# A change to a kernel

A Trainium2 kernel in raw Bass. Each change is traced through the code before it is run; then its result is given, and at the end why.

## The inputs

From the reference program:

~~~python
D_MODEL = 1024
BATCH = 1
SEQ = 256
DEPTH = 1
DEC_BATCH = 8
DEC_SEQ = 4
PAST_LEN = 2048
PAGE_SIZE = 128
CHUNK = 128
A_GROUPS = 8
A_WIDTH = D_MODEL
A_GROUP_DIM = A_WIDTH // A_GROUPS
CONV_CH = D_MODEL
CONV_WIDTH = 31
N_EXPERTS = 32
TOP_K = 4
D_EXPERT = D_MODEL
SWIGLU_LIMIT = 7.0
SWIGLU_ALPHA = 1.702
EXPERT_BLOCK = 128
EPS = 1e-5
PROJ_COLS = 2 * A_WIDTH + 2 * CONV_CH + 2 * D_MODEL
kernel_name = "gated_chunk_gmlp_conformer_moe_step"
_drawn_inputs = setup_inputs
def setup_inputs(seed: int = 0) -> dict:
    key = jax.random.key(seed)
    ks = iter(jax.random.split(key, 40))
    def nrm(shape, scale):
        return jax.random.normal(next(ks), shape, jnp.float32) * scale
    L, D, E, F = DEPTH, D_MODEL, N_EXPERTS, D_EXPERT
    return {
        "x_prompt": nrm((BATCH, SEQ, D), 1.0),
        "x_sample": nrm((DEC_BATCH, DEC_SEQ, D), 1.0),
        "cache_conv": nrm((L, DEC_BATCH, CONV_WIDTH - 1, CONV_CH), 0.5),
        "norm_mix_g": 1.0 + nrm((L, D), 0.02),
        "w_in": nrm((L, D, PROJ_COLS), D ** -0.5),
        "ln_v_g": 1.0 + nrm((L, A_WIDTH), 0.02),
        "ln_v_b": nrm((L, A_WIDTH), 0.02),
        "w_spatial": nrm((L, A_GROUPS, CHUNK, CHUNK), CHUNK ** -0.5),
        "b_spatial": 1.0 + nrm((L, A_GROUPS, CHUNK), 0.02),
        "w_branch_a": nrm((L, A_WIDTH, D), A_WIDTH ** -0.5),
        "conv_w": nrm((L, CONV_WIDTH, CONV_CH), CONV_WIDTH ** -0.5),
        "conv_b": nrm((L, CONV_CH), 0.02),
        "ln_conv_g": 1.0 + nrm((L, CONV_CH), 0.02),
        "ln_conv_b": nrm((L, CONV_CH), 0.02),
        "w_branch_b": nrm((L, CONV_CH, D), CONV_CH ** -0.5),
        "b_branch_b": nrm((L, D), 0.02),
        "b_gate_a": nrm((L, D), 0.02),
        "b_gate_b": nrm((L, D), 0.02),
        "w_out": nrm((L, D, D), D ** -0.5),
        "norm_ffn_g": 1.0 + nrm((L, D), 0.02),
        "w_router": nrm((L, D, E), D ** -0.5),
        "b_router": nrm((L, E), 0.01),
        "w_up": nrm((L, E, D, 2 * F), D ** -0.5),
        "b_up": nrm((L, E, 2 * F), 0.02),
        "w_down": nrm((L, E, F, D), F ** -0.5),
        "b_down": nrm((L, E, D), 0.02),
        "norm_final_g": 1.0 + nrm((D,), 0.02),
    }
def setup_inputs(seed=0):
    import zlib
    import numpy as np
    out = dict(_drawn_inputs(seed))
    spreads = {}
    factors = {'b_gate_a': 3.257, 'b_up': 5.465, 'b_down': 6.231, 'norm_final_g': 2.784}
    for name, (base, spread) in spreads.items():
        noise = np.random.default_rng([zlib.crc32(name.encode()), seed]).standard_normal(out[name].shape)
        drawn = base * np.exp(spread * noise) if base else spread * noise
        out[name] = __import__('jax').numpy.asarray(drawn.astype(out[name].dtype))
    for name, factor in factors.items():
        out[name] = (out[name] * factor).astype(out[name].dtype)
    return out
~~~

## The kernel

This version passes the check below. Parts that the changes do not touch are left out, as marked.

~~~python
import concourse.bass as bass
from concourse import mybir
from contextlib import ExitStack
F32 = mybir.dt.float32
I32 = mybir.dt.int32
ALU = mybir.AluOpType
ACT = mybir.ActivationFunctionType
AX = mybir.AxisListType
P = 128
D = 1024
KC = D // P
SEQ = 256
DB, DS = 8, 4
NS = DB * DS
T = SEQ + NS
NT = 3
ROWS = [P, P, NS]
W = 31
HIST = W - 1
SEG = HIST + DS
CB = HIST + SEQ + DB * SEG
G = 8
NE = 32
TOPK = 4
BLK = NE
QN = P // BLK
MAX_ROUNDS = -(-T // BLK)
MAX_ITEMS = NE + (T * TOPK) // BLK
COLUMN_MAX = MAX_ROUNDS * NE - 1
ROUND_BITS = 15 * NE
SLOTS = 12
SLOT = 2048
UP_SLOTS = 8
DOWN_SLOTS = SLOTS - UP_SLOTS
MIX_BLOCKS = 36
FILLS = MIX_BLOCKS // SLOTS
EPS = 1e-5
LIMIT = 7.0
ALPHA = 1.702
ABSENT = 4096.0
SENTINEL = 3.0e38
def token_slices(tt):
    return slice(tt * P, tt * P + ROWS[tt])
# ... lines 44 to 56 left out
def hybrid_layer(nc, a, out):
    with ExitStack() as ctx:
        def sb(name, shape, dt=F32):
            return ctx.enter_context(nc.sbuf_tensor(name, shape, dt))
        def sem(name):
            return ctx.enter_context(nc.semaphore(name))
        ring = sb("ring", [P, SLOTS, SLOT])
        xt = sb("xt", [P, NT, D])
        stage = sb("stage", [P, NT, D])
        hT = sb("hT", [P, KC, T])
        ident = sb("ident", [P, P])
        mean_w = sb("mean_w", [P, P])
        ones = sb("ones", [P, P])
# ... lines 70 to 78 left out
        WT = sb("WT", [P, G, P])
        WS = sb("WS", [NS, G, NS])
# ... lines 81 to 90 left out
        items = sb("items", [1, P], I32)
# ... lines 92 to 94 left out
        R1 = sb("R1", [P, KC * T])
# ... lines 96 to 98 left out
        def view(t, c):
            return t[:, :].rearrange("p (c t) -> p c t", c=c)
# ... lines 101 to 117 left out
        regs = {"big": big, "R1": R1, "R2": R2, "R4": R4}
        def carve(region, n, rows=P):
            lo = pos[region]
            pos[region] = lo + n
            assert pos[region] <= regs[region].shape[1]
            return regs[region][0:rows, lo:lo + n]
        xT = carve("big", KC * BLK).rearrange("p (k t) -> p k t", k=KC)
        raw, lin = carve("big", 512), carve("big", 512)
        xg, sg, gs = (carve("big", 256) for _ in range(3))
        actT = carve("R1", 256).rearrange("p (c q t) -> p c q t", c=4, q=2)
        out_sb = carve("R1", 512)
        sel = carve("R1", NT * BLK).rearrange("p (t j) -> p t j", t=NT)
        comb = carve("R1", NT * P).rearrange("p (t q j) -> p t q j", t=NT, q=QN)
        lg = carve("R1", NT * NE).rearrange("p (t e) -> p t e", t=NT)
        combT = carve("R2", NT * P)
# ... lines 133 to 136 left out
        mask = carve("R4", NT * NE).rearrange("p (t e) -> p t e", t=NT)
        gates = carve("R4", NT * NE).rearrange("p (t e) -> p t e", t=NT)
        rankm = carve("R4", NT * NE).rearrange("p (t e) -> p t e", t=NT)
        need = carve("R4", (MAX_ROUNDS - 1) * NE).rearrange("p (r e) -> p r e", e=NE)
        ends_a, ends_b, started, begins = (carve("R4", NE) for _ in range(4))
        item_expert, item_begin, item_column = (carve("R4", 1) for _ in range(3))
        fing = R3[:, 0:D]
        bank = [ctx.enter_context(nc.psum_tensor(f"bank{i}", [P, 512], F32)) for i in range(8)]
        UP, TB, Y2, Y3, XB, DN, Y0, Y1 = bank
        row_banks = ((Y0, Y1), (Y2, Y3), (Y0, Y1))
        tail_banks = ((Y0, Y1), (Y2, Y3), (UP, XB))
        slot_full = [sem(f"slot_full{k}") for k in range(SLOTS)]
        vec_in, cw_in, cache_in, wsp_in, bup_in, lnv_in, wr_in = (
            sem(n) for n in ("vec_in", "cw_in", "cache_in", "wsp_in", "bup_in", "lnv_in", "wr_in"))
        x_in = [sem(f"x_in{tt}") for tt in range(NT)]
        bdown_in, fing_in = sem("bdown_in"), sem("fing_in")
# ... lines 153 to 171 left out
        sp_ready, sp_evac = sem("sp_ready"), sem("sp_evac")
        yb_ready, yb_evac = sem("yb_ready"), sem("yb_evac")
        ya_ready, ya_evac = sem("ya_ready"), sem("ya_evac")
# ... lines 175 to 180 left out
        listed, list_turned = sem("listed"), sem("list_turned")
        logits_ready, shifted, exped, routed = (
            sem(n) for n in ("logits_ready", "shifted", "exped", "routed"))
        rank_ready, gT_ready, items_known = sem("rank_ready"), sem("gT_ready"), sem("items_known")
# ... lines 185 to 187 left out
        g1_ready, u1_ready, sig_ready, gs_ready, act_ready = (
            sem(n) for n in ("g1_ready", "u1_ready", "sig_ready", "gs_ready", "act_ready"))
        comb_ready, combT_turned, combT_ready = sem("comb_ready"), sem("combT_turned"), sem("combT_ready")
        pads_ready, out_ready, combined, y_added = (
            sem(n) for n in ("pads_ready", "out_ready", "combined", "y_added"))
        squared3, y_ready = sem("squared3"), sem("y_ready")
        dve_step, act_step = sem("dve_step"), sem("act_step")
        NORM_MIX, GATE_A, GATE_B, B_B, CONV_B, LNC_G, LNC_B, NORM_FFN = range(8)
        vec_names = ["norm_mix_g", "b_gate_a", "b_gate_b", "b_branch_b", "conv_b", "ln_conv_g",
                     "ln_conv_b", "norm_ffn_g"]
        def col(v, c):
            return cols[:, v, c:c + 1]
        def make_link(eng, s):
            n = [0]
            def link(ins, base=None):
                n[0] += 1
                ins.then_inc(s, 1)
                eng.wait_ge(s, n[0] if base is None else base + n[0])
            link.count = n
            return link
        def mix_block_used(n):
            if n < 8:
                return c_proj, 2 * n + 2
            if n < 24:
                return proj, 2 * (n - 8) + 2
            return (yb_ready, ya_ready, mo_ready)[(n - 24) // 4], 2 * (n % 4) + 2
        dev_inv = prod[:].rearrange("p b t k -> p (b t k)")[:, 0:T]
        def root(dst, src, scale):
            nc.scalar.activation(dst, src, ACT.Sqrt, bias=eps_col[0:src.shape[0], :], scale=scale
                                 ).then_inc(rooted, 1)
        def load_root_table():
            nc.scalar.activation(ss[:, 15:16], eps_col[:], ACT.Sqrt, bias=eps_col[:], scale=1.0)
        def copy_v(act, c):
            b = bank[4 + c % 2]
            act.wait_ge(v_transposed, c + 1)
            nc.scalar.copy(stage[:, 0:2, c * P:(c + 1) * P], b[:, 0:2 * P].rearrange("p (t d) -> p t d", t=2)
                           ).then_inc(v_rows, 1)
            nc.scalar.copy(stage[0:NS, 2, c * P:(c + 1) * P], b[0:NS, 2 * P:3 * P]).then_inc(v_rows, 1)
        def add_output(dve, banks, tt):
            r = ROWS[tt]
            for h in range(2):
                dst = xt[0:r, tt, h * 512:(h + 1) * 512]
                ins = nc.vector.tensor_tensor(dst, dst, banks[h][0:r, :], ALU.add)
            ins.then_inc(y_added, 1)
        def turn_v(pe, tr, c):
            pe.wait_ge(act_evac, c + 1)
            if c >= 2:
                pe.wait_ge(v_rows, 2 * (c - 1))
            for tt in range(NT):
                ins = tr(bank[4 + c % 2][0:ROWS[tt], tt * P:(tt + 1) * P], tmpc[:, c % 2, token_slices(tt)])
            ins.then_inc(v_transposed, 1)
        def turn_mixed(pe, tr, c):
            pe.wait_ge(mo_evac, c + 1)
            if c >= 4:
                pe.wait_ge(x2_ready, c - 3)
            for tt in range(NT):
                ins = tr(bank[4 + c % 4][0:ROWS[tt], tt * P:(tt + 1) * P], tmpc[:, c % 2, token_slices(tt)])
            ins.then_inc(mo_transposed, 1)
        block = ctx.enter_context(nc.Block())
        @block.sync
        def _(sp):
            def load(dst, src, done):
                sp.dma_start(dst, src).then_inc(done, 16)
            def load_block(n):
                if n >= SLOTS:
                    sp.wait_ge(*mix_block_used(n - SLOTS))
                load(ring[:, n % SLOTS, :].rearrange("p (k n) -> p k n", k=KC),
                     mix_block_source(n, a["w_in"], a["w_branch_a"], a["w_branch_b"], a["w_out"]),
                     slot_full[n % SLOTS])
# ... lines 257 to 279 left out
            def load_slot(e, k):
                if k < UP_SLOTS:
                    src = a["w_up"][0, bass.ds(e, 1), k * P:(k + 1) * P, :].rearrange("e p n -> (e p) n")
                    dst = ring[:, k, :]
                else:
                    j = k - UP_SLOTS
                    src = a["w_down"][0, bass.ds(e, 1), j * 256:(j + 1) * 256, :].rearrange(
                        "e (h p) n -> p (e h) n", p=P)
                    dst = ring[:, k, :].rearrange("p (h n) -> p h n", h=2)
                sp.dma_start(dst, src).then_inc(slot_full[k], 16)
# ... lines 290 to 311 left out
        def _(pool):
            nc.gpsimd.memset(cprompt[:, :, 0:HIST], 0.0).then_inc(history_zero, 1)
            nc.gpsimd.memset(ident[:], 0.0).then_inc(const_step, 1)
            nc.gpsimd.memset(ones[:], 1.0).then_inc(const_step, 1)
            nc.gpsimd.memset(below[:], 1.0).then_inc(const_step, 1)
            nc.gpsimd.memset(mean_w[:], 1.0 / D).then_inc(const_step, 1)
            nc.gpsimd.memset(bmask[:], 1.0).then_inc(const_step, 1)
            nc.gpsimd.memset(eps_col[:], EPS).then_inc(const_ready, 1)
            nc.gpsimd.iota(slot_ids[:], [[1, MAX_ROUNDS * BLK + BLK]], base=0, channel_multiplier=0,
                           allow_small_or_imprecise_dtypes=True).then_inc(const_step, 1)
            nc.gpsimd.iota(item_ids[:], [[0, 1]], base=0, channel_multiplier=1,
                           allow_small_or_imprecise_dtypes=True).then_inc(const_step, 1)
            pool.wait_ge(const_step, 7)
            nc.gpsimd.affine_select(out=ident[:], in_=ident[:], compare_op=ALU.not_equal, fill=1.0, base=0,
                                    pattern=[[-1, P]], channel_multiplier=1).then_inc(const_ready, 1)
            nc.gpsimd.affine_select(out=below[:], in_=below[:], compare_op=ALU.is_gt, fill=0.0, base=0,
                                    pattern=[[1, P]], channel_multiplier=-1).then_inc(const_ready, 1)
            nc.gpsimd.affine_select(out=bmask[:], in_=bmask[:], compare_op=ALU.is_ge, fill=0.0, base=0,
                                    pattern=[[-DS, DB]], channel_multiplier=1).then_inc(const_step, 1)
            pool.wait_ge(const_step, 8)
            nc.gpsimd.affine_select(out=bmask[:], in_=bmask[:], compare_op=ALU.is_ge, fill=0.0, base=DS - 1,
                                    pattern=[[DS, DB]], channel_multiplier=-1).then_inc(const_ready, 1)
            for_rows = a["cache_conv"][0, :, DS:HIST, :]
            pool.dma_start(out["conv_state_sample"][0, :, 0:HIST - DS, :], for_rows
                           ).then_inc(old_rows_stored, 16)
            pool.wait_ge(evac_early, 5)
            for c in range(KC):
                pool.wait_ge(gate_sig, c + 1)
                nc.gpsimd.tensor_tensor(cprompt[:, c, HIST:HIST + SEQ], tmpv[:, c % 2, 0:SEQ],
                                        tmpc[:, c % 2, 0:SEQ], ALU.mult)
                nc.gpsimd.tensor_tensor(csample[:, c, :, HIST:SEG],
                                        tmpv[:, c % 2, SEQ:T].rearrange("p (b t) -> p b t", b=DB),
                                        tmpc[:, c % 2, SEQ:T].rearrange("p (b t) -> p b t", b=DB), ALU.mult
                                        ).then_inc(glu_ready, 1)
            pool.wait_ge(glu_ready, KC)
            nc.gpsimd.tensor_copy(glu_tail[:].rearrange("p c (b t) -> p c b t", b=DB),
                                  csample[:, :, :, HIST:SEG]).then_inc(tail_packed, 1)
            nc.gpsimd.affine_select(out=WT[:], in_=WT[:], compare_op=ALU.is_ge, fill=0.0, base=0,
                                    pattern=[[0, G], [1, P]], channel_multiplier=-1).then_inc(wt_masked, 1)
            for c in range(KC):
                if c >= 1:
                    pool.wait_ge(prod_used, c)
                for t in range(DS):
                    nc.gpsimd.tensor_tensor(prod[:, :, t, :], csample[:, c, :, t:t + W],
                                            convw[:, c:c + 1, :].to_broadcast([P, DB, W]), ALU.mult
                                            ).then_inc(prod_ready, 1)
            pool.wait_ge(sp_evac, 2 * G)
            pool.wait_ge(yb_ready, KC)
            for lo in (BLK, 64 + BLK):
                nc.gpsimd.memset(out_sb[lo:lo + BLK, :], 0.0).then_inc(pads_ready, 1)
            pool.wait_ge(ya_ready, KC)
            for lo in (BLK, 64 + BLK):
                nc.gpsimd.memset(combT[lo:lo + BLK, :], 0.0).then_inc(pads_ready, 1)
        @block.scalar
        def _(act):
            act.wait_ge(pads_zero, 2)
# ... lines 368 to 378 left out
            for c in range(KC):
# ... lines 380 to 382 left out
                nc.scalar.activation(tmpc[:, c % 2, :], bank[4 * (c // 2 % 2) + 2 + c % 2][:, 0:T], ACT.Sigmoid)
                nc.scalar.copy(tmpv[:, c % 2, :], bank[4 * (c // 2 % 2) + c % 2][:, 0:T]).then_inc(gate_sig, 1)
            for n in range(4 * KC):
                kind, c = divmod(n, KC)
# ... lines 387 to 439 left out
            for c in range(KC):
                act.wait_ge(mo_ready, c + 1)
                if c >= 2:
                    act.wait_ge(mo_transposed, c - 1)
                nc.scalar.copy(tmpc[:, c % 2, :], bank[c % 4][:, 0:T]).then_inc(mo_evac, 1)
                if c == 5:
                    act.wait_ge(v_stored, 16)
# ... lines 447 to 452 left out
            for tt in range(NT):
                nc.scalar.activation(stage[:, tt, D // 2:D], xt[:, tt, D // 2:D], ACT.Square,
                                     accum_out=ss[:, tt:tt + 1]).then_inc(squared2, 1)
            for h in range(2):
                act.dma_start(out_sb[64 * h:64 * h + NE, :], a["b_down"][0, :, h * 512:(h + 1) * 512]
                              ).then_inc(bdown_in, 16)
            act.dma_start(fing, a["norm_final_g"].rearrange("(l d) -> l d", l=1).to_broadcast([P, D])
                          ).then_inc(fing_in, 16)
# ... lines 461 to 465 left out
            act.wait_ge(shifted, 1)
            nc.scalar.activation(gates[:], gates[:], ACT.Exp).then_inc(exped, 1)
            act.wait_ge(gT_ready, 1)
            act.wait_ge(pads_ready, 4)
            nc.scalar.copy(combT[0:NE, 0:T], DN[0:NE, 0:T])
            nc.scalar.copy(combT[64:64 + NE, 0:T], DN[0:NE, 0:T]).then_inc(combT_ready, 1)
            def take_rows(i):
                act.wait_ge(gathered, i + 1)
                nc.scalar.copy(xg, XB[:, 0:256]).then_inc(rows_ready, 1)
            def take_raw(i):
                act.wait_ge(up_used, i * UP_SLOTS + UP_SLOTS)
                nc.scalar.copy(raw, UP[:, :]).then_inc(raw_ready, 1)
            def finish(i):
                act.wait_ge(g1_ready, i + 1)
                nc.scalar.activation(sg.rearrange("p (c t) -> p c t", c=4), lin.rearrange("p (c t) -> p c t", c=4)[:, :, 0:64],
                                     ACT.Sigmoid, scale=ALPHA).then_inc(sig_ready, 1)
                act.wait_ge(combT_turned, i + 1)
                nc.scalar.copy(combT, TB[:, 0:NT * P]).then_inc(combT_ready, 1)
                act.wait_ge(down_used, i * DOWN_SLOTS + DOWN_SLOTS)
                act.wait_ge(combined, i * NT + NT)
                nc.scalar.copy(out_sb, DN[:, :]).then_inc(out_ready, 1)
            take_rows(0)
            act.wait_ge(items_known, 1)
            bodies = act.value_load(n_bodies[0:1, 0:1], min_val=NE - 1, max_val=MAX_ITEMS - 1)
            with act.Fori(0, bodies) as i:
# ... lines 491 to 497 left out
            for tt in range(NT):
                act.wait_ge(y_added, bodies * NT + (NT + tt + 1))
                nc.scalar.activation(stage[:, tt, :], xt[:, tt, :], ACT.Square, accum_out=ss[:, tt:tt + 1]
                                     ).then_inc(squared3, 1)
# ... lines 502 to 504 left out
        def _(dve):
            link = make_link(dve, dve_step)
            V = nc.vector
            V.memset(xt[NS:64, 2, :], 0.0).then_inc(pads_zero, 1)
            V.memset(xt[64:P, 2, :], 0.0).then_inc(pads_zero, 1)
            dve.wait_ge(const_ready, 4)
            V.tensor_copy(rep4[:], ident[0:DS, 0:DS].unsqueeze(1).to_broadcast([DS, DB, DS])
# ... lines 512 to 536 left out
            def select(column):
                rank0 = column & ROUND_BITS
                expert = column & (NE - 1)
                for tt in range(NT):
                    ins = V.tensor_scalar(sel[:, tt, :], slot_ids[:, bass.ds(rank0, BLK)],
                                          rankm[:, tt, bass.ds(expert, 1)], None, ALU.is_equal)
                ins.then_inc(sel_ready, 1)
            def select_weighted(column):
                rank0 = column & ROUND_BITS
                expert = column & (NE - 1)
                for tt in range(NT):
                    ins = V.tensor_scalar(comb[:, tt], slot_ids[:, bass.ds(rank0, BLK)].unsqueeze(1).to_broadcast([P, QN, BLK]),
                                          rankm[:, tt, bass.ds(expert, 1)], gates[:, tt, bass.ds(expert, 1)],
                                          ALU.is_equal, ALU.mult)
                ins.then_inc(comb_ready, 1)
            def take_x(i):
                dve.wait_ge(rows_turned, i + 1)
                V.tensor_tensor(xT, XB[:, 256:512].rearrange("p (k t) -> p k t", k=KC),
                                cols[:, NORM_FFN, :].unsqueeze(2).to_broadcast([P, KC, BLK]), ALU.mult
                                ).then_inc(xT_ready, 1)
# ... lines 557 to 569 left out
            def convolve_sample(tiles):
                for c in tiles:
                    dve.wait_ge(prod_ready, DS * (c + 1))
                    tail = conv[:, c, SEQ:T]
                    V.tensor_reduce(tail, prod[:].rearrange("p b t k -> p (b t) k"), AX.X, ALU.add
                                    ).then_inc(prod_used, 1)
                    dve.wait_ge(prod_used, c + 1)
                    V.tensor_scalar(tail, tail, col(CONV_B, c), None, ALU.add).then_inc(conv_done, 1)
# ... lines 578 to 670 left out
            for lo, hi in ((NS, 64), (64, P)):
                V.memset(gates[lo:hi, 2, :], 0.0)
                link(V.memset(mask[lo:hi, 2, :], 0.0))
            V.tensor_scalar(rankm[:], mask[:], ABSENT, -ABSENT, ALU.mult, ALU.add).then_inc(routed, 1)
            dve.wait_ge(rank_ready, 1)
            rps = bank[1][:, 0:NT * NE].rearrange("p (t e) -> p t e", t=NT)
# ... lines 677 to 682 left out
                                      rankm[:, tt, 0:1], gates[:, tt, 0:1], ALU.is_equal, ALU.mult)
            ins.then_inc(comb_ready, 1)
            for r in range(1, MAX_ROUNDS):
                ins = V.tensor_scalar(need[:, r - 1, :], bank[2][:, 0:NE], float(BLK * r), None, ALU.is_gt)
            link(ins)
            link(V.tensor_reduce(ends_a, need.rearrange("p r e -> p e r"), AX.X, ALU.add))
            link(V.tensor_scalar(ends_a, ends_a, 1.0, None, ALU.add))
# ... lines 690 to 701 left out
            link(V.tensor_scalar(item_expert, item_ids[:, 0:1], src[:, NE - 1:NE], None, ALU.is_lt))
            V.tensor_tensor(item_column, item_column, item_expert, ALU.mult).then_inc(listed, 1)
            V.tensor_scalar(items_before[:], src[0:1, :], 1.0, None, ALU.subtract)
            V.tensor_scalar(n_bodies[:], src[0:1, NE - 1:NE], 1.0, None, ALU.subtract)
            dve.wait_ge(list_turned, 1)
            V.tensor_copy(items[:], Y3[0:1, 0:P]).then_inc(items_known, 1)
            dve.wait_ge(items_known, 1)
            select(dve.value_load(items[0:1, 1:2], min_val=0, max_val=COLUMN_MAX))
            dve.wait_ge(combined, 1)
            add_output(dve, row_banks[0], 0)
            bodies = dve.value_load(n_bodies[0:1, 0:1], min_val=NE - 1, max_val=MAX_ITEMS - 1)
            lin3 = lin.rearrange("p (c t) -> p c t", c=4)
            sg3, gs3 = (t.rearrange("p (c t) -> p c t", c=4) for t in (sg, gs))
            def activate(i, column):
                dve.wait_ge(raw_turned, i + 1)
                bias = bupT[:, bass.ds(column & (NE - 1), 1), :].rearrange("p e f -> p (e f)")
                V.tensor_tensor(lin.rearrange("p (f t) -> p f t", f=16), TB[:, :].rearrange("p (f t) -> p f t", f=16),
                                bias.unsqueeze(2).to_broadcast([P, 16, BLK]), ALU.add).then_inc(biased, 1)
                dve.wait_ge(biased, i + 1)
                V.tensor_scalar(lin3[:, :, 0:64], lin3[:, :, 0:64], LIMIT, None, ALU.min).then_inc(g1_ready, 1)
                V.tensor_scalar(lin3[:, :, 64:P], lin3[:, :, 64:P], LIMIT, -LIMIT, ALU.min, ALU.max).then_inc(u1_ready, 1)
            def swish(i):
                dve.wait_ge(g1_ready, i + 1)
                dve.wait_ge(sig_ready, i + 1)
                V.tensor_tensor(gs3, lin3[:, :, 0:64], sg3, ALU.mult).then_inc(gs_ready, 1)
                dve.wait_ge(u1_ready, i + 1)
                dve.wait_ge(gs_ready, i + 1)
                V.scalar_tensor_tensor(actT.rearrange("p c q t -> p c (q t)"), lin3[:, :, 64:P], 1.0, gs3, ALU.add, ALU.mult
                                       ).then_inc(act_ready, 1)
            def add_before(i):
                for tt in (1, 2):
                    dve.wait_ge(combined, i * NT + (tt + 1))
                    add_output(dve, row_banks[tt], tt)
            with dve.Fori(0, bodies) as i:
                column, column1, column2 = (
                    dve.value_load(items[0:1, bass.ds(i + n, 1)], min_val=0, max_val=COLUMN_MAX) for n in range(3))
                activate(i, column)
                take_x(i + 1)
                swish(i)
                dve.wait_ge(combT_turned, i + 1)
                select_weighted(column1)
                dve.wait_ge(gathered, i + 2)
                select(column2)
                add_before(i)
                dve.wait_ge(combined, i * NT + (NT + 1))
                add_output(dve, row_banks[0], 0)
            activate(bodies, dve.value_load(items[0:1, bass.ds(bodies, 1)], min_val=0, max_val=COLUMN_MAX))
            swish(bodies)
            add_before(bodies)
            def scale_rows(tt):
                dve.wait_ge(rooted, 6 + tt)
                V.reciprocal(ss[:, 4 + tt:5 + tt], ss[:, 4 + tt:5 + tt]).then_inc(sums_added, 1)
                dve.wait_ge(sums_added, 2 + tt)
                V.scalar_tensor_tensor(xt[:, tt, :], xt[:, tt, :], ss[:, 4 + tt:5 + tt], fing, ALU.mult, ALU.mult
                                       ).then_inc(y_ready, 1)
            dve.wait_ge(fing_in, 16)
            for tt in range(NT):
                dve.wait_ge(combined, bodies * NT + (NT + tt + 1))
                add_output(dve, tail_banks[tt], tt)
                if tt >= 1:
                    scale_rows(tt - 1)
            scale_rows(NT - 1)
        @block.tensor
        def _(pe):
            mm = nc.tensor.matmul
            def tr(dst, src):
                n = src.shape[0]
                return nc.tensor.transpose(dst, src, ident[0:n, 0:n])
            pe.wait_ge(const_ready, 4)
            pe.wait_ge(vec_in, 16 * 8)
            tr(bank[7][:, 0:8 * KC], vecrows[:]).then_inc(pe_early, 1)
            pe.wait_ge(evac_early, 1)
            pe.wait_ge(xs_ready, NT)
# ... lines 775 to 779 left out
            def gather():
                for tt in range(NT):
                    for q in range(QN):
                        ins = mm(XB[q * BLK:(q + 1) * BLK, 0:256], sel[:, tt, :], stage[:, tt, q * 256:(q + 1) * 256],
                                 start=tt == 0, stop=tt == NT - 1)
                ins.then_inc(gathered, 1)
            def turn_rows(i):
                pe.wait_ge(rows_ready, i + 1)
                turned = XB[:, 256:512].rearrange("p (q h t) -> p h q t", q=QN, h=2)
                for h in range(2):
                    ins = tr(turned[:, h], xg[:, h * P:(h + 1) * P])
                ins.then_inc(rows_turned, 1)
            def combine(tt, banks):
                for h in range(2):
                    ins = mm(banks[h][:, :], combT[64 * h:64 * h + 64, tt * P:(tt + 1) * P],
                             out_sb[64 * h:64 * h + 64, :], start=True, stop=True)
                ins.then_inc(combined, 1)
            def project(n, h, dst, src):
                w = ring[:, n % SLOTS, :].rearrange("p (k n) -> p k n", k=KC)
                if h == 0:
                    pe.wait_ge(slot_full[n % SLOTS], 16 * (n // SLOTS + 1))
                for k in range(KC):
                    ins = mm(dst[:, 0:T], w[:, k, h * P:(h + 1) * P], src[:, k, :], start=k == 0, stop=k == KC - 1)
                return ins
# ... lines 804 to 918 left out
                    ins = mm(bank[1][:, tt * NE:(tt + 1) * NE], (below if t2 == tt else ones)[:], mask[:, t2, :],
                             start=t2 == 0, stop=t2 == tt)
            for t2 in range(NT):
                ins = mm(bank[2][:, 0:NE], ones[:], mask[:, t2, :], start=t2 == 0, stop=t2 == NT - 1)
            ins.then_inc(rank_ready, 1)
            for tt in range(NT):
                r = ROWS[tt]
                ins = tr(bank[5][0:NE, tt * P:tt * P + r], gates[0:r, tt, :])
            ins.then_inc(gT_ready, 1)
            pe.wait_ge(sel_ready, 1)
            gather()
            turn_rows(0)
            pe.wait_ge(bdown_in, 32)
            pe.wait_ge(combT_ready, 1)
            combine(0, row_banks[0])
            pe.wait_ge(listed, 1)
            tr(Y3[0:1, 0:P], item_column).then_inc(list_turned, 1)
            def up(k, fills):
                pe.wait_ge(slot_full[k], fills)
                for g in range(4):
                    ins = mm(UP[g * BLK:(g + 1) * BLK, :], xT[:, k, :], ring[:, k, g * 512:(g + 1) * 512],
                             start=k == 0, stop=k == UP_SLOTS - 1)
                ins.then_inc(up_used, 1)
            def down(j, fills):
                pe.wait_ge(slot_full[UP_SLOTS + j], fills)
                for h in range(2):
                    f = 2 * j + h
                    for z in range(2):
                        lo = (2 * z + h) * BLK
                        ins = mm(DN[lo:lo + BLK, :], actT[:, f % 4, f // 4, :],
                                 ring[:, UP_SLOTS + j, h * D + z * 512:h * D + (z + 1) * 512],
                                 start=j == 0, stop=j == DOWN_SLOTS - 1)
                ins.then_inc(down_used, 1)
            def turn_raw(i):
                pe.wait_ge(raw_ready, i + 1)
                for c in range(4):
                    ins = tr(TB[:, c * P:(c + 1) * P], raw[:, c * P:(c + 1) * P])
                ins.then_inc(raw_turned, 1)
            def combine_before(i):
                combine(1, row_banks[1])
                pe.wait_ge(y_added, i * NT + 1)
                combine(2, row_banks[2])
            def turn_weights(i):
                pe.wait_ge(comb_ready, i + 1)
                pe.wait_ge(biased, i + 1)
                for tt in range(NT):
                    ins = tr(TB[:, tt * P:(tt + 1) * P], comb[:, tt].rearrange("p q j -> p (q j)"))
                ins.then_inc(combT_turned, 1)
            pe.wait_ge(xT_ready, 1)
            for k in range(UP_SLOTS):
                up(k, 16 * (FILLS + 1))
            pe.wait_ge(items_known, 1)
            bodies = pe.value_load(n_bodies[0:1, 0:1], min_val=NE - 1, max_val=MAX_ITEMS - 1)
            with pe.Fori(0, bodies) as i:
# ... lines 973 to 975 left out
                pe.wait_ge(sel_ready, i + 2)
                gather()
                turn_raw(i)
                combine_before(i)
                turn_rows(i + 1)
                turn_weights(i)
                pe.wait_ge(xT_ready, i + 2)
                for k in range(UP_SLOTS):
                    up(k, after)
                    if k == 0:
                        pe.wait_ge(act_ready, i + 1)
                    if k < DOWN_SLOTS:
                        down(k, here)
                    if k == 5:
                        pe.wait_ge(combT_ready, i + 2)
                        pe.wait_ge(out_ready, i + 1)
                        pe.wait_ge(y_added, i * NT + NT)
                        combine(0, row_banks[0])
            last = (pe.value_load(items[0:1, bass.ds(bodies, 1)], min_val=0, max_val=COLUMN_MAX) & (NE - 1)) * 16 \
                + 16 * (FILLS + 1)
            turn_raw(bodies)
            combine_before(bodies)
            turn_weights(bodies)
            pe.wait_ge(act_ready, bodies + 1)
            for j in range(DOWN_SLOTS):
                down(j, last)
            pe.wait_ge(combT_ready, bodies + 2)
            pe.wait_ge(out_ready, bodies + 1)
            pe.wait_ge(y_added, bodies * NT + NT)
            for tt in range(NT):
                combine(tt, tail_banks[tt])
INPUTS = ["x_prompt", "x_sample", "cache_conv", "norm_mix_g", "w_in", "ln_v_g", "ln_v_b", "w_spatial", "b_spatial",
          "w_branch_a", "conv_w", "conv_b", "ln_conv_g", "ln_conv_b", "w_branch_b", "b_branch_b", "b_gate_a",
          "b_gate_b", "w_out", "norm_ffn_g", "w_router", "b_router", "w_up", "b_up", "w_down", "b_down",
          "norm_final_g"]
OUTPUTS = {"y_prompt": (1, SEQ, D), "y_sample": (DB, DS, D), "conv_state_prompt": (1, 1, HIST, D),
           "conv_state_sample": (1, DB, HIST, D), "chunk_v_sample": (1, DB, DS, D)}
def kernel(**inputs):
# ... lines 1014 to 1018 left out
    for name in INPUTS:
        x = np.ascontiguousarray(inputs[name])
        arrays[f"in_{name}"] = x
        a[name] = nc.dram_tensor(f"in_{name}", x.shape, F32, kind="ExternalInput").ap()
    for name, shape in OUTPUTS.items():
        out[name] = nc.dram_tensor(f"out_{name}", shape, F32, kind="ExternalOutput").ap()
# ... lines 1025 to 1028 left out
~~~

## The check

Each version is built for the chip and then run in the instruction-level simulator with its race detector on. The run must end, and the outputs must be finite and agree with the reference within bounds. A version can fail by a data race, a semaphore race, a deadlock, NaN or inf, wrong values, a read of memory that it has not written, or a refusal by the build. The simulator fills memory that was never written with NaN and refuses most reads of bytes that still belong to an earlier tile. The race detector takes semaphore waits and drains, with what follows from them, as order. Queue order serves between TensorE's matmuls and transposes, except in the row-tile case below; on another engine it does not order a compute instruction's write after an earlier compute instruction's read, whatever the distance. It also counts as data races, when nothing orders them, two engines on one PSUM bank and 32-partition quadrant, reads included; two matmuls from different row tiles of one tiling mode into one bank and quadrant; and two Pool instructions in which different Q7 cores both read or both write the same 16 partitions, the cores being counted from each operand's start partition. A wait on an engine's compute instruction covers its earlier compute instructions. Most reads of SBUF or PSUM bytes last written under another tensor's name are refused, padding included.

## Change 1, to the kernel above

~~~diff
--- before.py
+++ after.py
@@ -125,7 +125,7 @@
         raw, lin = carve("big", 512), carve("big", 512)
         xg, sg, gs = (carve("big", 256) for _ in range(3))
         actT = carve("R1", 256).rearrange("p (c q t) -> p c q t", c=4, q=2)
-        out_sb = carve("R1", 512)
+        out_sb = carve("R1", 256)
         sel = carve("R1", NT * BLK).rearrange("p (t j) -> p t j", t=NT)
         comb = carve("R1", NT * P).rearrange("p (t q j) -> p t q j", t=NT, q=QN)
         lg = carve("R1", NT * NE).rearrange("p (t e) -> p t e", t=NT)
@@ -141,10 +141,12 @@
         ends_a, ends_b, started, begins = (carve("R4", NE) for _ in range(4))
         item_expert, item_begin, item_column = (carve("R4", 1) for _ in range(3))
         fing = R3[:, 0:D]
-        bank = [ctx.enter_context(nc.psum_tensor(f"bank{i}", [P, 512], F32)) for i in range(8)]
-        UP, TB, Y2, Y3, XB, DN, Y0, Y1 = bank
-        row_banks = ((Y0, Y1), (Y2, Y3), (Y0, Y1))
-        tail_banks = ((Y0, Y1), (Y2, Y3), (UP, XB))
+        banks = ctx.enter_context(nc.psum_tensor("banks", [P, 8, 512], F32))
+        bank = [banks[:, i, :] for i in range(8)]
+        UP, TB, XB, DN = bank[0:4]
+        low, high = banks[:, 0:4, :], banks[:, 4:8, :]
+        row_out = (high[:, :, 0:256], high[:, :, 256:512], high[:, :, 0:256])
+        tail_out = (high[:, :, 0:256], low[:, :, 0:256], high[:, :, 256:512])
         slot_full = [sem(f"slot_full{k}") for k in range(SLOTS)]
         vec_in, cw_in, cache_in, wsp_in, bup_in, lnv_in, wr_in = (
             sem(n) for n in ("vec_in", "cw_in", "cache_in", "wsp_in", "bup_in", "lnv_in", "wr_in"))
@@ -188,8 +190,8 @@
         g1_ready, u1_ready, sig_ready, gs_ready, act_ready = (
             sem(n) for n in ("g1_ready", "u1_ready", "sig_ready", "gs_ready", "act_ready"))
         comb_ready, combT_turned, combT_ready = sem("comb_ready"), sem("combT_turned"), sem("combT_ready")
-        pads_ready, out_ready, combined, y_added = (
-            sem(n) for n in ("pads_ready", "out_ready", "combined", "y_added"))
+        out_ready, combined, y_added = (
+            sem(n) for n in ("out_ready", "combined", "y_added"))
         squared3, y_ready = sem("squared3"), sem("y_ready")
         dve_step, act_step = sem("dve_step"), sem("act_step")
         NORM_MIX, GATE_A, GATE_B, B_B, CONV_B, LNC_G, LNC_B, NORM_FFN = range(8)
@@ -223,12 +225,10 @@
             nc.scalar.copy(stage[:, 0:2, c * P:(c + 1) * P], b[:, 0:2 * P].rearrange("p (t d) -> p t d", t=2)
                            ).then_inc(v_rows, 1)
             nc.scalar.copy(stage[0:NS, 2, c * P:(c + 1) * P], b[0:NS, 2 * P:3 * P]).then_inc(v_rows, 1)
-        def add_output(dve, banks, tt):
+        def add_output(dve, rows, tt):
             r = ROWS[tt]
-            for h in range(2):
-                dst = xt[0:r, tt, h * 512:(h + 1) * 512]
-                ins = nc.vector.tensor_tensor(dst, dst, banks[h][0:r, :], ALU.add)
-            ins.then_inc(y_added, 1)
+            dst = xt[0:r, tt, :].rearrange("p (q n) -> p q n", q=QN)
+            nc.vector.tensor_tensor(dst, dst, rows[0:r], ALU.add).then_inc(y_added, 1)
         def turn_v(pe, tr, c):
             pe.wait_ge(act_evac, c + 1)
             if c >= 2:
@@ -355,13 +355,6 @@
                     nc.gpsimd.tensor_tensor(prod[:, :, t, :], csample[:, c, :, t:t + W],
                                             convw[:, c:c + 1, :].to_broadcast([P, DB, W]), ALU.mult
                                             ).then_inc(prod_ready, 1)
-            pool.wait_ge(sp_evac, 2 * G)
-            pool.wait_ge(yb_ready, KC)
-            for lo in (BLK, 64 + BLK):
-                nc.gpsimd.memset(out_sb[lo:lo + BLK, :], 0.0).then_inc(pads_ready, 1)
-            pool.wait_ge(ya_ready, KC)
-            for lo in (BLK, 64 + BLK):
-                nc.gpsimd.memset(combT[lo:lo + BLK, :], 0.0).then_inc(pads_ready, 1)
         @block.scalar
         def _(act):
             act.wait_ge(pads_zero, 2)
@@ -453,8 +446,8 @@
             for tt in range(NT):
                 nc.scalar.activation(stage[:, tt, D // 2:D], xt[:, tt, D // 2:D], ACT.Square,
                                      accum_out=ss[:, tt:tt + 1]).then_inc(squared2, 1)
-            for h in range(2):
-                act.dma_start(out_sb[64 * h:64 * h + NE, :], a["b_down"][0, :, h * 512:(h + 1) * 512]
+            for q in range(QN):
+                act.dma_start(out_sb[q * BLK:(q + 1) * BLK, :], a["b_down"][0, :, q * 256:(q + 1) * 256]
                               ).then_inc(bdown_in, 16)
             act.dma_start(fing, a["norm_final_g"].rearrange("(l d) -> l d", l=1).to_broadcast([P, D])
                           ).then_inc(fing_in, 16)
@@ -466,9 +459,7 @@
             act.wait_ge(shifted, 1)
             nc.scalar.activation(gates[:], gates[:], ACT.Exp).then_inc(exped, 1)
             act.wait_ge(gT_ready, 1)
-            act.wait_ge(pads_ready, 4)
-            nc.scalar.copy(combT[0:NE, 0:T], DN[0:NE, 0:T])
-            nc.scalar.copy(combT[64:64 + NE, 0:T], DN[0:NE, 0:T]).then_inc(combT_ready, 1)
+            nc.scalar.copy(combT[:, 0:T], UP[:, 0:T]).then_inc(combT_ready, 1)
             def take_rows(i):
                 act.wait_ge(gathered, i + 1)
                 nc.scalar.copy(xg, XB[:, 0:256]).then_inc(rows_ready, 1)
@@ -480,10 +471,10 @@
                 nc.scalar.activation(sg.rearrange("p (c t) -> p c t", c=4), lin.rearrange("p (c t) -> p c t", c=4)[:, :, 0:64],
                                      ACT.Sigmoid, scale=ALPHA).then_inc(sig_ready, 1)
                 act.wait_ge(combT_turned, i + 1)
+                act.wait_ge(combined, i * NT + NT)
                 nc.scalar.copy(combT, TB[:, 0:NT * P]).then_inc(combT_ready, 1)
                 act.wait_ge(down_used, i * DOWN_SLOTS + DOWN_SLOTS)
-                act.wait_ge(combined, i * NT + NT)
-                nc.scalar.copy(out_sb, DN[:, :]).then_inc(out_ready, 1)
+                nc.scalar.copy(out_sb, DN[:, 0:256]).then_inc(out_ready, 1)
             take_rows(0)
             act.wait_ge(items_known, 1)
             bodies = act.value_load(n_bodies[0:1, 0:1], min_val=NE - 1, max_val=MAX_ITEMS - 1)
@@ -683,7 +674,7 @@
                                       rankm[:, tt, 0:1], gates[:, tt, 0:1], ALU.is_equal, ALU.mult)
             ins.then_inc(comb_ready, 1)
             for r in range(1, MAX_ROUNDS):
-                ins = V.tensor_scalar(need[:, r - 1, :], bank[2][:, 0:NE], float(BLK * r), None, ALU.is_gt)
+                ins = V.tensor_scalar(need[:, r - 1, :], bank[3][:, 384:384 + NE], float(BLK * r), None, ALU.is_gt)
             link(ins)
             link(V.tensor_reduce(ends_a, need.rearrange("p r e -> p e r"), AX.X, ALU.add))
             link(V.tensor_scalar(ends_a, ends_a, 1.0, None, ALU.add))
@@ -704,11 +695,11 @@
             V.tensor_scalar(items_before[:], src[0:1, :], 1.0, None, ALU.subtract)
             V.tensor_scalar(n_bodies[:], src[0:1, NE - 1:NE], 1.0, None, ALU.subtract)
             dve.wait_ge(list_turned, 1)
-            V.tensor_copy(items[:], Y3[0:1, 0:P]).then_inc(items_known, 1)
+            V.tensor_copy(items[:], DN[0:1, 0:P]).then_inc(items_known, 1)
             dve.wait_ge(items_known, 1)
             select(dve.value_load(items[0:1, 1:2], min_val=0, max_val=COLUMN_MAX))
             dve.wait_ge(combined, 1)
-            add_output(dve, row_banks[0], 0)
+            add_output(dve, row_out[0], 0)
             bodies = dve.value_load(n_bodies[0:1, 0:1], min_val=NE - 1, max_val=MAX_ITEMS - 1)
             lin3 = lin.rearrange("p (c t) -> p c t", c=4)
             sg3, gs3 = (t.rearrange("p (c t) -> p c t", c=4) for t in (sg, gs))
@@ -728,26 +719,27 @@
                 dve.wait_ge(gs_ready, i + 1)
                 V.scalar_tensor_tensor(actT.rearrange("p c q t -> p c (q t)"), lin3[:, :, 64:P], 1.0, gs3, ALU.add, ALU.mult
                                        ).then_inc(act_ready, 1)
-            def add_before(i):
-                for tt in (1, 2):
-                    dve.wait_ge(combined, i * NT + (tt + 1))
-                    add_output(dve, row_banks[tt], tt)
+            def add_before(i, tt):
+                dve.wait_ge(combined, i * NT + (tt + 1))
+                add_output(dve, row_out[tt], tt)
             with dve.Fori(0, bodies) as i:
                 column, column1, column2 = (
                     dve.value_load(items[0:1, bass.ds(i + n, 1)], min_val=0, max_val=COLUMN_MAX) for n in range(3))
                 activate(i, column)
                 take_x(i + 1)
                 swish(i)
+                add_before(i, 1)
                 dve.wait_ge(combT_turned, i + 1)
                 select_weighted(column1)
                 dve.wait_ge(gathered, i + 2)
                 select(column2)
-                add_before(i)
+                add_before(i, 2)
                 dve.wait_ge(combined, i * NT + (NT + 1))
-                add_output(dve, row_banks[0], 0)
+                add_output(dve, row_out[0], 0)
             activate(bodies, dve.value_load(items[0:1, bass.ds(bodies, 1)], min_val=0, max_val=COLUMN_MAX))
             swish(bodies)
-            add_before(bodies)
+            add_before(bodies, 1)
+            add_before(bodies, 2)
             def scale_rows(tt):
                 dve.wait_ge(rooted, 6 + tt)
                 V.reciprocal(ss[:, 4 + tt:5 + tt], ss[:, 4 + tt:5 + tt]).then_inc(sums_added, 1)
@@ -757,7 +749,7 @@
             dve.wait_ge(fing_in, 16)
             for tt in range(NT):
                 dve.wait_ge(combined, bodies * NT + (NT + tt + 1))
-                add_output(dve, tail_banks[tt], tt)
+                add_output(dve, tail_out[tt], tt)
                 if tt >= 1:
                     scale_rows(tt - 1)
             scale_rows(NT - 1)
@@ -789,10 +781,11 @@
                 for h in range(2):
                     ins = tr(turned[:, h], xg[:, h * P:(h + 1) * P])
                 ins.then_inc(rows_turned, 1)
-            def combine(tt, banks):
-                for h in range(2):
-                    ins = mm(banks[h][:, :], combT[64 * h:64 * h + 64, tt * P:(tt + 1) * P],
-                             out_sb[64 * h:64 * h + 64, :], start=True, stop=True)
+            def combine(tt, rows):
+                for q in range(QN):
+                    ins = mm(rows[:, q, :],
+                             combT[q * BLK:(q + 1) * BLK, tt * P:(tt + 1) * P],
+                             out_sb[q * BLK:(q + 1) * BLK, :], start=True, stop=True)
                 ins.then_inc(combined, 1)
             def project(n, h, dst, src):
                 w = ring[:, n % SLOTS, :].rearrange("p (k n) -> p k n", k=KC)
@@ -919,20 +912,22 @@
                     ins = mm(bank[1][:, tt * NE:(tt + 1) * NE], (below if t2 == tt else ones)[:], mask[:, t2, :],
                              start=t2 == 0, stop=t2 == tt)
             for t2 in range(NT):
-                ins = mm(bank[2][:, 0:NE], ones[:], mask[:, t2, :], start=t2 == 0, stop=t2 == NT - 1)
+                ins = mm(bank[3][:, 384:384 + NE], ones[:], mask[:, t2, :], start=t2 == 0, stop=t2 == NT - 1)
             ins.then_inc(rank_ready, 1)
             for tt in range(NT):
                 r = ROWS[tt]
-                ins = tr(bank[5][0:NE, tt * P:tt * P + r], gates[0:r, tt, :])
+                for q in range(QN):
+                    ins = mm(UP[q * NE:(q + 1) * NE, tt * P:tt * P + r], gates[0:r, tt, :], ident[0:r, 0:r],
+                             start=True, stop=True)
             ins.then_inc(gT_ready, 1)
             pe.wait_ge(sel_ready, 1)
             gather()
             turn_rows(0)
-            pe.wait_ge(bdown_in, 32)
+            pe.wait_ge(bdown_in, 16 * QN)
             pe.wait_ge(combT_ready, 1)
-            combine(0, row_banks[0])
+            combine(0, row_out[0])
             pe.wait_ge(listed, 1)
-            tr(Y3[0:1, 0:P], item_column).then_inc(list_turned, 1)
+            tr(DN[0:1, 0:P], item_column).then_inc(list_turned, 1)
             def up(k, fills):
                 pe.wait_ge(slot_full[k], fills)
                 for g in range(4):
@@ -943,21 +938,19 @@
                 pe.wait_ge(slot_full[UP_SLOTS + j], fills)
                 for h in range(2):
                     f = 2 * j + h
-                    for z in range(2):
-                        lo = (2 * z + h) * BLK
-                        ins = mm(DN[lo:lo + BLK, :], actT[:, f % 4, f // 4, :],
-                                 ring[:, UP_SLOTS + j, h * D + z * 512:h * D + (z + 1) * 512],
-                                 start=j == 0, stop=j == DOWN_SLOTS - 1)
+                    for q in range(QN):
+                        ins = mm(DN[q * BLK:(q + 1) * BLK, 0:256], actT[:, f % 4, f // 4, :],
+                                 ring[:, UP_SLOTS + j, h * D + q * 256:h * D + (q + 1) * 256],
+                                 start=f == 0, stop=f == KC - 1)
                 ins.then_inc(down_used, 1)
             def turn_raw(i):
                 pe.wait_ge(raw_ready, i + 1)
                 for c in range(4):
                     ins = tr(TB[:, c * P:(c + 1) * P], raw[:, c * P:(c + 1) * P])
                 ins.then_inc(raw_turned, 1)
-            def combine_before(i):
-                combine(1, row_banks[1])
-                pe.wait_ge(y_added, i * NT + 1)
-                combine(2, row_banks[2])
+            def combine_before(i, tt):
+                pe.wait_ge(y_added, i * NT + tt)
+                combine(tt, row_out[tt])
             def turn_weights(i):
                 pe.wait_ge(comb_ready, i + 1)
                 pe.wait_ge(biased, i + 1)
@@ -976,7 +969,7 @@
                 pe.wait_ge(sel_ready, i + 2)
                 gather()
                 turn_raw(i)
-                combine_before(i)
+                combine_before(i, 1)
                 turn_rows(i + 1)
                 turn_weights(i)
                 pe.wait_ge(xT_ready, i + 2)
@@ -986,24 +979,30 @@
                         pe.wait_ge(act_ready, i + 1)
                     if k < DOWN_SLOTS:
                         down(k, here)
-                    if k == 5:
+                    if k == 3:
+                        combine_before(i, 2)
+                    if k == 6:
                         pe.wait_ge(combT_ready, i + 2)
                         pe.wait_ge(out_ready, i + 1)
                         pe.wait_ge(y_added, i * NT + NT)
-                        combine(0, row_banks[0])
+                        combine(0, row_out[0])
             last = (pe.value_load(items[0:1, bass.ds(bodies, 1)], min_val=0, max_val=COLUMN_MAX) & (NE - 1)) * 16 \
                 + 16 * (FILLS + 1)
             turn_raw(bodies)
-            combine_before(bodies)
+            combine_before(bodies, 1)
             turn_weights(bodies)
             pe.wait_ge(act_ready, bodies + 1)
             for j in range(DOWN_SLOTS):
                 down(j, last)
+                if j == 1:
+                    combine_before(bodies, 2)
             pe.wait_ge(combT_ready, bodies + 2)
             pe.wait_ge(out_ready, bodies + 1)
             pe.wait_ge(y_added, bodies * NT + NT)
             for tt in range(NT):
-                combine(tt, tail_banks[tt])
+                if tt == 2:
+                    pe.wait_ge(y_added, bodies * NT + (NT + 1))
+                combine(tt, tail_out[tt])
 INPUTS = ["x_prompt", "x_sample", "cache_conv", "norm_mix_g", "w_in", "ln_v_g", "ln_v_b", "w_spatial", "b_spatial",
           "w_branch_a", "conv_w", "conv_b", "ln_conv_g", "ln_conv_b", "w_branch_b", "b_branch_b", "b_gate_a",
           "b_gate_b", "w_out", "norm_ffn_g", "w_router", "b_router", "w_up", "b_up", "w_down", "b_down",
~~~

### Trace

1. Hunks in order.
- `out_sb` shrinks to [128, 256] in R1; `sel`, `comb`, `lg` move down 256 elements.
- One PSUM tensor `banks`; UP=0, TB=1, XB=2, DN=3; `row_out` uses halves of banks 4–7; `tail_out[1]` uses banks 0–3.
- `pads_ready` is removed.
- `add_output` becomes one VectorE add over four banks.
- The Pool pad memsets go, with waits on `sp_evac`, `yb_ready`, `ya_ready`.
- `b_down` loads in four DMAs on `bdown_in`.
- ScalarE copies `combT[:, 0:T]` from UP.
- `finish`: the `combined` wait moves before the `combT` copy; `out_sb` comes from `DN[:, 0:256]`.
- `need` reads `bank[3][:, 384:416]`; `items` reads DN.
- `add_before` splits per tile; tile 1 follows `swish`.
- `combine`: four K=32 matmuls into `rows[:, q, :]`.
- Counts go to bank 3; the gate transposes become matmuls into UP; `bdown_in` 64; the list transpose goes to DN.
- `down`: four column tiles, 256 wide.
- `combine_before` splits; `combine(0)` moves to k=6; the tail gains a wait.

2. Are the new operands legal? `combine` reads `combT` and `out_sb` at partitions 0, 32, 64, 96 and writes 128×256 fp32 into bank 4+q. The Trainium skill (TensorE: Matmul & The Clock Gate) allows tile positions at 0/32/64/96. Each row tile has its own bank, so no row-tile collision arises inside one call. The add has one PSUM input with a later step of one 2 KiB bank, landing in the next bank. Gate matmuls: lhsT [r, 32], rhs [r, r], output 32 partitions × r. Shapes agree.

3. Values of `down`. f runs 0..7; `start` is true at f=0 for each q, on separate quadrants of DN. Quadrant q accumulates output columns q·256..q·256+255 over all eight f. `out_sb` rows q·32.. hold that quarter, `comb` is broadcast over QN=4, and `dst` splits "(q n)" with n=256. The `b_down` quarters match, and four DMAs give 4×16 = 64 = `16 * QN`. All 128 rows of `out_sb` are loaded, so the pads are unneeded.

4. Who writes `combT[:, T:384]` before the first read? The first copy covers columns 0:288. The read at tt=2 covers 256:384 and first occurs in `combine_before(0, 2)`. The removed memsets covered only rows 32:64 and 96:128, so rows 0:32 relied on earlier R2 content already. The writer of that content is in left-out lines. The affected output rows 32.. are not added, since `rows[0:r]` has r=32. Nothing printed decides a failure here.

5. Removed waits. ScalarE's write to `combT` lost `pads_ready`, which carried `ya_ready`. It keeps `gT_ready`, incremented by a later TensorE instruction, and a wait covers that engine's earlier ones. The `b_down` DMA never waited on `pads_ready`; its wider footprint against earlier R1 users depends on left-out lines.

6. Semaphore numbering. `combined`: the prologue gives 1; trip i gives 3i+2 (tile 1), 3i+3 (tile 2), 3i+4 (tile 0). `y_added` counts alike. Banks 4–7 now serve all three tiles, so each combine must follow the previous add. Trip 0: `combine_before(0,1)` waits `y_added`≥1, `combine_before(0,2)` waits ≥2, `combine(0)` waits ≥3. Trip 5: 16, 17, 18. Each add waits on its own `combined` value, so TensorE and VectorE alternate on those banks.

7. Does the alternation deadlock? Trip 0 on VectorE: `activate` needs `raw_turned` 1; `take_x(1)` needs `rows_turned` 2, issued after `combine_before(0,1)`, whose `y_added` 1 came from the prologue. `swish(0)` needs `sig_ready` 1, the first act of `finish`. `add_before(0,1)` then gives `y_added` 2. TensorE needs `act_ready` 1 at k=0 and `y_added` 2 at k=3, both available. ScalarE's `combined`≥3 is met at k=3, after `down(3)`. It then copies `combT` and `out_sb`, which k=6 awaits. `add_before(0,2)` needs only `combT_turned` 1, `gathered` 2 and `combined` 3 beforehand. No cycle in the printed lines; the ScalarE loop body is left out.

8. Overwrites of `combT` and `out_sb`. Both copies follow `combined`≥3i+3, the last reader of the old contents. `down` of trip i+1 writes DN after `out_ready` i+1 at k=6 of trip i. These close.

9. Tail, with b = `bodies`. `combine(0)` waits `y_added`≥3b+3. `combine(1)` writes banks 0–3: UP was read before `raw_ready` b+1, TB before `combT_ready` b+2 and `biased`, XB before `xT_ready` b+1, DN before `out_ready` b+1. The concurrent add of tile 0 reads banks 4–7 only. `combine(2)` waits 3b+4, the tile 0 add. The add of tile 1 reads banks 0–3 while `combine(2)` writes 4–7. Ordered.

10. Prologue, bank by bank.
- Bank 0: gate matmuls write it, ScalarE reads after `gT_ready`, and `up(0)` follows `pe.wait_ge(combT_ready, 1)`.
- Bank 1: `rps` is read by VectorE before the first `sel` can be formed from ranks; TB is next written in trip 0, after `items_known`.
- Bank 2: `gather` and `turn_rows(0)` now own it, and the counts moved away to bank 3. ScalarE reads after `gathered`, TensorE writes after `rows_ready`, VectorE reads after `rows_turned`.
- Bank 3: `need` reads after `rank_ready`; `tr(DN[0:1, 0:P], item_column)` waits `listed` 1, a later VectorE instruction. `V.tensor_copy(items...)` waits `list_turned`; `down(0)` comes after `pe.wait_ge(items_known, 1)`.
- Banks 4–7: `combine(0)` follows `sel_ready` and `combT_ready`, covering earlier VectorE and ScalarE reads.
The earlier writers and readers of banks 0 and 3 (logits, transposes) sit in left-out lines. The gate matmuls follow the rank matmuls, which read `mask` and so stand behind routing.

11. Two row tiles into one bank across instructions? Queue order does not serve there. Across `combine` calls bank 4+q always takes row tile q. In the tail, `combine(1)` row tile q writes bank q, whose earlier TensorE writes were followed by semaphore chains (step 9). The tt=2 gate matmul has K=32 at row tile 0 while tt=0,1 have K=128, a different tiling mode starting at the same row. `start=True` on them clears bits only; per the Trainium skill (PSUM — Partial Sum Buffer) data in other columns stays readable. The count group in bank 3 begins with `start`, so it overwrites.

12. Same-engine neighbours. `add_before(i,1)` writes `xt` tile 1; its previous write, trip i−1, is ordered through `y_added` to `combine` to `combined`. `select_weighted` and `select` keep their waits on `combT_turned` and `gathered`.

13. Weighing. No certain fault appears in the printed lines. The riskiest new access is TensorE writing one half of banks 4–7 while VectorE reads the other half; `pe.wait_ge(y_added, i * NT + tt)` and the tail's `bodies * NT + (NT + 1)` close it. What remains possible is a race from the moved R1 carve offsets or renumbered banks in left-out lines, then a build refusal. The forecast is a pass.

Verdict before the run: it passes the check (chance of passing: 69 in 100).

### Result

The version passed the check. It also gave the right result on a Trainium2 chip.

## Why change 1 passed

A near version failed with a data race:

~~~text
PsumBankConflict: PSUM bank conflict (core 0): PE WRITE(bank6) and the earlier PE WRITE(bank6) both use PSUM bank 6, partitions 0-31, and nothing orders them: the earlier instruction is PE instruction #838 and engine PE is only synchronized with PE instructions through #835. PSUM collision: two Tensor Engine matmuls from different row tiles (stationary operands at SBUF partitions 0 and 32, tiling mode 32x128) write the same PSUM bank quadrant (partitions 0-127 and 0-127) without ordering. The PE array runs different row tiles of one tiling mode concurrently; on trn2 this is NRT error 1004 (PSUM_COLLISION) at 4 or more fp32 columns per matmul and silently wrong sums at 1-2 columns.
[cut]
~~~

From that version to this one (the hunks that bear on the fault; 10 others are left out):

~~~diff
--- before.py
+++ after.py
@@ -142,8 +142,10 @@
         item_expert, item_begin, item_column = (carve("R4", 1) for _ in range(3))
         fing = R3[:, 0:D]
-        bank = [ctx.enter_context(nc.psum_tensor(f"bank{i}", [P, 512], F32)) for i in range(8)]
-        UP, TB, Y2, Y3, XB, DN, Y0, Y1 = bank
-        row_banks = ((Y0, Y1), (Y2, Y3), (Y0, Y1))
-        tail_banks = ((Y0, Y1), (Y2, Y3), (UP, XB))
+        banks = ctx.enter_context(nc.psum_tensor("banks", [P, 8, 512], F32))
+        bank = [banks[:, i, :] for i in range(8)]
+        UP, TB, XB, DN = bank[0:4]
+        low, high = banks[:, 0:4, :], banks[:, 4:8, :]
+        row_out = (high[:, :, 0:256], high[:, :, 256:512], high[:, :, 0:256])
+        tail_out = (high[:, :, 0:256], low[:, :, 0:256], high[:, :, 256:512])
         slot_full = [sem(f"slot_full{k}") for k in range(SLOTS)]
         vec_in, cw_in, cache_in, wsp_in, bup_in, lnv_in, wr_in = (
@@ -224,10 +226,8 @@
                            ).then_inc(v_rows, 1)
             nc.scalar.copy(stage[0:NS, 2, c * P:(c + 1) * P], b[0:NS, 2 * P:3 * P]).then_inc(v_rows, 1)
-        def add_output(dve, banks, tt):
+        def add_output(dve, rows, tt):
             r = ROWS[tt]
-            for h in range(2):
-                dst = xt[0:r, tt, h * 512:(h + 1) * 512]
-                ins = nc.vector.tensor_tensor(dst, dst, banks[h][0:r, :], ALU.add)
-            ins.then_inc(y_added, 1)
+            dst = xt[0:r, tt, :].rearrange("p (q n) -> p q n", q=QN)
+            nc.vector.tensor_tensor(dst, dst, rows[0:r], ALU.add).then_inc(y_added, 1)
         def turn_v(pe, tr, c):
             pe.wait_ge(act_evac, c + 1)
@@ -781,7 +782,7 @@
                     ins = tr(turned[:, h], xg[:, h * P:(h + 1) * P])
                 ins.then_inc(rows_turned, 1)
-            def combine(tt, banks):
-                for q in (0, 2, 1, 3):
-                    ins = mm(banks[q // 2][:, (q % 2) * 256:(q % 2 + 1) * 256],
+            def combine(tt, rows):
+                for q in range(QN):
+                    ins = mm(rows[:, q, :],
                              combT[q * BLK:(q + 1) * BLK, tt * P:(tt + 1) * P],
                              out_sb[q * BLK:(q + 1) * BLK, :], start=True, stop=True)
@@ -948,8 +949,7 @@
                     ins = tr(TB[:, c * P:(c + 1) * P], raw[:, c * P:(c + 1) * P])
                 ins.then_inc(raw_turned, 1)
-            def combine_before(i):
-                combine(1, row_banks[1])
-                pe.wait_ge(y_added, i * NT + 1)
-                combine(2, row_banks[2])
+            def combine_before(i, tt):
+                pe.wait_ge(y_added, i * NT + tt)
+                combine(tt, row_out[tt])
             def turn_weights(i):
                 pe.wait_ge(comb_ready, i + 1)
@@ -980,22 +980,28 @@
                     if k < DOWN_SLOTS:
                         down(k, here)
-                    if k == 5:
+                    if k == 3:
+                        combine_before(i, 2)
+                    if k == 6:
                         pe.wait_ge(combT_ready, i + 2)
                         pe.wait_ge(out_ready, i + 1)
                         pe.wait_ge(y_added, i * NT + NT)
-                        combine(0, row_banks[0])
+                        combine(0, row_out[0])
             last = (pe.value_load(items[0:1, bass.ds(bodies, 1)], min_val=0, max_val=COLUMN_MAX) & (NE - 1)) * 16 \
                 + 16 * (FILLS + 1)
             turn_raw(bodies)
-            combine_before(bodies)
+            combine_before(bodies, 1)
             turn_weights(bodies)
             pe.wait_ge(act_ready, bodies + 1)
             for j in range(DOWN_SLOTS):
                 down(j, last)
+                if j == 1:
+                    combine_before(bodies, 2)
             pe.wait_ge(combT_ready, bodies + 2)
             pe.wait_ge(out_ready, bodies + 1)
             pe.wait_ge(y_added, bodies * NT + NT)
             for tt in range(NT):
-                combine(tt, tail_banks[tt])
+                if tt == 2:
+                    pe.wait_ge(y_added, bodies * NT + (NT + 1))
+                combine(tt, tail_out[tt])
 INPUTS = ["x_prompt", "x_sample", "cache_conv", "norm_mix_g", "w_in", "ln_v_g", "ln_v_b", "w_spatial", "b_spatial",
           "w_branch_a", "conv_w", "conv_b", "ln_conv_g", "ln_conv_b", "w_branch_b", "b_branch_b", "b_gate_a",
~~~

The weak point is `combine`, which now issues four K=32 matmuls with stationary operands at partitions 0, 32, 64 and 96, each writing all 128 output partitions. The Trainium skill (PSUM — Partial Sum Buffer) states that different row tiles may not use one bank at the same time and that software must keep them apart. The message agrees: error 1004 at 4 or more fp32 columns.

The near version wrote `banks[q // 2][:, (q % 2) * 256:(q % 2 + 1) * 256]` in the order `(0, 2, 1, 3)`. With `(Y0, Y1)` as banks 6 and 7, q=0 and q=1 both land in bank 6, from partitions 0 and 32, as the message reports. Disjoint columns and one matmul between them gave no order. The call is likely the first `combine(0, row_banks[0])`. The original kernel was safe because its two K=64 row tiles wrote separate banks, `banks[h]`.

This version writes `rows[:, q, :]`, a view of `high = banks[:, 4:8, :]` or `low`, so each row tile has its own bank. The price is that the token tiles share banks 4–7. `pe.wait_ge(y_added, i * NT + tt)` and the tail's `bodies * NT + (NT + 1)`, with the kept waits for `i * NT + NT` and `bodies * NT + NT` before tile 0, hold each such `combine` until VectorE's previous add from those banks has finished. No run of this bank map without these waits is shown.

The trace in hindsight. Step 2 decided it: "Each row tile has its own bank". Step 11 extended this across calls, and steps 6 and 9 closed the sharing of banks 4–7 with VectorE; the trip 5 waits recount to 16, 17, 18.

Steps 4, 5, 7 and 10 rested partly on left-out lines: the earlier writer of `combT[:, T:384]`, earlier R1 users under the `b_down` loads, the ScalarE loop body, the `rps` read, and earlier users of banks 0 and 3. The pass settles these doubts for the check, as it does step 13's possible build refusal. Step 13 ranked the TensorE and VectorE sharing as riskiest; the near version failed on row tiles instead.

To carry over. When a change splits a matmul into row tiles (stationary operands starting at different partitions), map each tile to its PSUM bank: two row tiles of one tiling mode that write the same 32-partition quadrant need separate banks, or a wait or an explicit drain between them, since disjoint columns and issue order do not separate them. If the new bank map makes several outputs share banks, check that each write waits for the previous reader of those banks.
